# A change to a kernel

A Trainium2 kernel in raw Bass. Each change is traced through the code before it is run; then its result is given, and at the end why.

## The inputs

From the reference program:

~~~python
D_MODEL = 1024
BATCH = 1
SEQ = 512
DEPTH = 2
GRID_W = 64
D_MIX = D_MODEL
ATTN_WIDTH = D_MIX // 2
SSD_WIDTH = D_MIX - ATTN_WIDTH
HEAD_DIM = 64
N_Q_HEADS = ATTN_WIDTH // HEAD_DIM
N_KV_HEADS = 2
KV_WIDTH = N_KV_HEADS * HEAD_DIM
Q_BLOCK = 128
ROPE_THETA = 10000.0
ROPE_AXIS_DIM = HEAD_DIM // 2
SSD_HEAD_DIM = 64
SSD_HEADS = SSD_WIDTH // SSD_HEAD_DIM
SSD_GROUPS = 2
D_STATE = 128
D_CONV = 5
CONV_PAD = D_CONV // 2
CHUNK = 128
CONV_CH = SSD_WIDTH + 2 * SSD_GROUPS * D_STATE
DT_MIN = 0.001
DT_MAX = 0.1
D_IN_PROJ = ATTN_WIDTH + 2 * KV_WIDTH + SSD_WIDTH + CONV_CH + 2 * SSD_HEADS
D_FF = -(-8 * D_MODEL // (3 * 256)) * 256
EPS = 1e-6
CTX_LEN = 256
RMS_EPS = 1e-6
N_MOD = 6
SHORT_W = 3
HY_WIDTH = 512
HY_EMB = 33
HY_FF = 64
HY_FAST = 0.3
HY_SLOW = 1.5
HY_TARGET = 1e-2
HY_SHIFT = 0.05
ML_HEADS = 4
ML_HEAD_DIM = 128
ML_WIDTH = ML_HEADS * ML_HEAD_DIM
ML_CHUNK = 64
IN0_COLS = 3 * HY_WIDTH + 4 * ML_WIDTH + 4 * ML_HEADS
MLA_HEADS = 8
MLA_NOPE = 128
def setup_inputs(seed=0):
    out = dict(first_inputs(seed))
    for name, value in second_inputs(seed + 1).items():
        if name != "x":
            out[name + "_2"] = value
    return out
def setup_inputs(seed=0):
    import zlib
    import numpy as np
    out = dict(_drawn_inputs(seed))
    spreads = {}
    factors = {'q_norm_w': 8.0,
     'k_norm_w': 8.0,
     'conv_b': 3.528,
     'ssd_norm_w': 3.073,
     'norm_ffn_w': 3.036,
     'final_norm_w': 2.734,
     'ctx_2': 2.999,
     'ada_b_0_2': 2.719,
     'norm_mix_0_2': 8.0,
     'norm_ffn_0_2': 31.701,
     'hy_conv_b_2': 8.0,
     'hy_fb1_2': 8.0,
     'hy_fb2_2': 8.0,
     'hy_freq_2': 8.0,
     'ml_norm_g_2': 200.0,
     'ffn_conv_b_0_2': 49.492,
     'ada_b_1_2': 3.098,
     'norm_mix_1_2': 38.583,
     'norm_ffn_1_2': 48.178,
     'mla_q_norm_2': 47.778,
     'mla_kv_norm_2': 59.402,
     'ffn_conv_b_1_2': 64.0,
     'final_norm_2': 24.664,
     'ml_conv_w_2': 8.0,
     'ml_gate_b_2': 3.432}
    for name, (base, spread) in spreads.items():
        noise = np.random.default_rng([zlib.crc32(name.encode()), seed]).standard_normal(out[name].shape)
        drawn = base * np.exp(spread * noise) if base else spread * noise
        out[name] = jnp.asarray(drawn.astype(out[name].dtype))
    for name, factor in factors.items():
        out[name] = (out[name] * factor).astype(out[name].dtype)
    return out
~~~

## The kernel

This version passes the check below. Parts that the changes do not touch are left out, as marked.

~~~python
from contextlib import ExitStack, contextmanager
from itertools import count
import numpy as np
import concourse.bass as bass
from concourse import mybir
F32 = mybir.dt.float32
F32R = mybir.dt.float32r
ALU = mybir.AluOpType
ACT = mybir.ActivationFunctionType
AX = mybir.AxisListType
P = 128
D = 1024
KT = D // P
CTX, SEQ = 256, 512
TOK = CTX + SEQ
# ... lines 16 to 45 left out
class Ring:
# ... lines 47 to 56 left out
    def cols(self, n):
        return self.tiles[n].shape[-1]
# ... lines 59 to 76 left out
    def products(self, pe, n, outs, pairs, before=None):
# ... lines 78 to 89 left out
class Modulation:
    def __init__(self, nc, ctx, weights, out, place):
        self.w, self.out, self.tiles = weights, out, weights.shape[0]
# ... lines 93 to 98 left out
        self.ready = ctx.enter_context(nc.semaphore("conditions_ready", num=108))
# ... lines 100 to 108 left out
    def compute(self, dve):
# ... lines 110 to 113 left out
        if a < self.tiles:
# ... lines 115 to 117 left out
            dve.tensor_tensor_reduce(out=self.prod[:], in0=self.tile[:, a % 2], in1=self.cond[:, 0], scale=1.0,
                                     scalar=0.0, op0=ALU.mult, op1=ALU.add, accum_out=self.out[:, a, 0:1])
            dve.tensor_tensor_reduce(out=self.tile[:, a % 2], in0=self.tile[:, a % 2], in1=self.cond[:, 1], scale=1.0,
                                     scalar=0.0, op0=ALU.mult, op1=ALU.add,
                                     accum_out=self.out[:, a, 1:2]).then_inc(self.used, 1)
class ShiftRows:
    FIRST = 5
    COUNTS = ["row_spread", "row_copied", "up_rows_even", "up_rows_odd", "up_rows_used"]
    def __init__(self, Z, weights, shift, place):
        self.Z, self.w, self.shift, self.n = Z, weights, shift, weights.shape[0]
# ... lines 128 to 140 left out
    def compute(self, dve):
        a, self.computed = self.computed, self.computed + 1
        if 0 <= a < self.n:
# ... lines 144 to 146 left out
            dve.tensor_tensor_reduce(out=self.prod[:], in0=self.tile[:, a % 2], in1=self.row[:], scale=1.0, scalar=0.0,
                                     op0=ALU.mult, op1=ALU.add, accum_out=self.cols[:, a:a + 1]).then_inc(used, 1)
# ... lines 149 to 165 left out
class Form:
    def __init__(self, segs, cuts, base):
        self.segs, self.cuts, self.base = segs, cuts, base
# ... lines 169 to 185 left out
class Line:
# ... lines 187 to 193 left out
    def take(self, name, n):
        base = self.counts[name]
        self.counts[name] += n
        return base
# ... lines 198 to 207 left out
    def buffer(self, name, shape, offset, dtype=F32):
        return self.nc.alloc_sbuf_tensor_at(unique(name), shape, dtype, offset=self.place + offset)
    def slot(self, t, a, w):
        return self.banks[:, 2 * (t % 3):2 * (t % 3) + 2].rearrange("p b c -> p (b c)")[:, a:a + w]
    def outs(self, t, form, extra=0):
        wide = [w + extra * (n == len(form.cuts) - 1) for n, (_, w) in enumerate(form.cuts)]
        return [self.slot(t, form.base + a, w) for (a, _), w in zip(form.cuts, wide)]
# ... lines 215 to 254 left out
        self.Z, self.segs, self.after = Z, segs, after
# ... lines 256 to 260 left out
        self.before = 0
    def use(self, tiles):
        self.before = tiles
    def sums(self, pe):
        Z, S = self.Z, self.Z.K["squares"][:, self.span]
# ... lines 266 to 319 left out
class Enter(Stage):
# ... lines 321 to 327 left out
        Z, H, S = self.Z, self.H, self.Z.K["squares"]
# ... lines 329 to 339 left out
    def vector(self, dve):
        Z, H, S = self.Z, self.H, self.Z.K["squares"][:, self.span]
        for k in range(KT):
# ... lines 343 to 349 left out
            if k:
# ... lines 351 to 353 left out
                dve.tensor_tensor(S, S, self.sq[:, k % 2, self.span], ALU.add).then_inc(Z.sums_added, 1)
class Residual(Stage):
# ... lines 356 to 359 left out
        self.scaled, self.H, self.squares, self.after, self.kept, self.ada = scaled, H, squares, after, kept, ada
# ... lines 361 to 421 left out
    def vector(self, dve):
        Z, H = self.Z, self.H
        def follow(j):
# ... lines 425 to 430 left out
            if self.squares and j:
# ... lines 432 to 435 left out
                dve.tensor_tensor(S, S, self.sq[:, j % 2], ALU.add).then_inc(Z.sums_added, 1)
# ... lines 437 to 440 left out
        for j in range(self.n):
            t = self.t0 + j
            dve.wait_ge(Z.R.product, self.first + j + 1)
            for p, (a, w) in enumerate(self.segs):
                ps, x = Z.slot(t, self.form.base + self.form.at[p], w), self.x[:, j, a:a + w]
# ... lines 446 to 449 left out
                elif self.gate is None:
                    last = dve.tensor_tensor(x, ps, x, ALU.add)
                else:
                    last = dve.scalar_tensor_tensor(x, ps, self.gate(j, p), x, ALU.mult, ALU.add)
            last.then_inc(Z.evacuated, 1)
            Z.R.rest(dve, self.first + j + 2)
            if self.scaled:
                dve.wait_ge(Z.evacuated, t + 1)
                dve.tensor_tensor(self.x[:, j, self.span], self.x[:, j, self.span], self.tmp[:, j % 2, self.span],
                                  ALU.add).then_inc(Z.x_ready, 1)
# ... lines 460 to 466 left out
class Up(Stage):
# ... lines 468 to 539 left out
    def vector(self, dve):
# ... lines 541 to 571 left out
        def convolved(i):
# ... lines 573 to 576 left out
            base = self.H.form.base
            shifts = base + self.total
# ... lines 579 to 587 left out
            for p, (at, w) in enumerate(self.H.padded):
                last = dve.tensor_tensor(self.A[:, at:at + w], Z.slot(t, base + pieces[p][0], w), scale(p), ALU.mult)
# ... lines 590 to 598 left out
            dve.tensor_scalar(o, self.raw[:, lo:lo + span], taps[:, f, 1:2], bias[:, f, 0:1],
                              ALU.mult, ALU.add).then_inc(Z.conv_step, 1)
            dve.wait_ge(Z.conv_step, self.step0 + 2 * i + 1)
            dve.scalar_tensor_tensor(o, self.raw[:, lo - 1:lo - 1 + span], taps[:, f, 0:1], o,
                                     ALU.mult, ALU.add).then_inc(Z.conv_step, 1)
            dve.wait_ge(Z.conv_step, self.step0 + 2 * i + 2)
            dve.scalar_tensor_tensor(o, self.raw[:, lo + 1:lo + 1 + span], taps[:, f, 2:3], o,
                                     ALU.mult, ALU.add).then_inc(Z.conv_ready, 1)
# ... lines 607 to 611 left out
            last = dve.tensor_tensor(h[:, 0:self.total], Z.slot(t + 1, base, self.total),
# ... lines 613 to 618 left out
            for p, (at, w) in enumerate(self.H.padded):
                v, place = self.H.v[p], pieces[p][0]
                last = dve.scalar_tensor_tensor(h[:, place:place + w], h[:, place:place + w],
                                                self.rows.cols[:, 2 * f + 1:2 * f + 2] if self.rows
                                                else Z.slot(t + 1, shifts + v, 1),
                                                self.A[:, at:at + w], ALU.add, ALU.mult)
# ... lines 625 to 641 left out
class Shifted(Stage):
# ... lines 643 to 718 left out
    def vector(self, dve):
# ... lines 720 to 722 left out
        base = H.form.base
        shifts = base + H.form.total
        dve.memset(self.raw[:], 0.0).then_inc(Z.pads_zero, 1)
        self.norm.invert(dve)
        for j, (_, _, conv, _) in enumerate(self.kinds):
# ... lines 728 to 735 left out
            for p, (at, w) in enumerate(H.padded):
                a = H.tokens[p][0]
                last = dve.tensor_tensor(self.A[:, j % 2, at:at + w], Z.slot(t, base + H.pieces[p][0], w), K["rstd"][:, a:a + w],
# ... lines 739 to 751 left out
            dve.tensor_scalar(o, raw[:, lo:lo + span], self.taps[:, conv, 1:2], self.bias[:, conv, 0:1],
                              ALU.mult, ALU.add).then_inc(Z.conv_step, 1)
            dve.wait_ge(Z.conv_step, self.step0 + 2 * m + 1)
            dve.scalar_tensor_tensor(o, raw[:, lo - 1:lo - 1 + span], self.taps[:, conv, 0:1], o,
                                     ALU.mult, ALU.add).then_inc(Z.conv_step, 1)
            dve.wait_ge(Z.conv_step, self.step0 + 2 * m + 2)
            dve.scalar_tensor_tensor(o, raw[:, lo + 1:lo + 1 + span], self.taps[:, conv, 2:3], o,
                                     ALU.mult, ALU.add).then_inc(Z.conv_ready, 1)
# ... lines 760 to 785 left out
        self.after = after
# ... lines 787 to 789 left out
        self.before = tiles
# ... lines 791 to 885 left out
class Plain(Stage):
    def __init__(self, Z, tiles, rhs, form, high, low, rest=None, paired=None, also=None, after=None, home=None):
        self.also, self.after, self.home = also, after, home
# ... lines 889 to 895 left out
    def product(self, j):
        return self.Z.slot(self.t0 + j, self.form.base, self.form.total)
# ... lines 898 to 1026 left out
        self.Z, self.w, self.high, self.low, self.source, self.after = Z, w, high, low, source, after
# ... lines 1028 to 1030 left out
class Values(Stage):
# ... lines 1032 to 1084 left out
    def vector(self, dve):
# ... lines 1086 to 1097 left out
        for n, x in enumerate(self.tiles):
# ... lines 1099 to 1103 left out
            dve.tensor_tensor(x, x, self.turned, ALU.add).then_inc(on["rope_turned"], 1)
# ... lines 1105 to 1232 left out
class FirstMix(Stage):
# ... lines 1234 to 1243 left out
    def __init__(self, Z, c, layer, H, norm, h_base):
# ... lines 1245 to 1250 left out
        def buf(name, shape, dtype=F32, offset=None):
            size = int(np.prod(shape[1:])) * ROW
# ... lines 1253 to 1255 left out
            b = Z.buffer(name, shape, offset, dtype)
# ... lines 1257 to 1269 left out
        self.S = buf("states", [P, 2, 3, SEQ])
# ... lines 1271 to 1391 left out
    def tiles_vector(self, dve):
# ... lines 1393 to 1399 left out
        for j, name in enumerate(IN_TILES):
# ... lines 1401 to 1422 left out
            if 0 <= m < 8:
# ... lines 1424 to 1426 left out
                for q in range(1, 5):
                    if q > 1:
                        self.wait(dve, "tap", 3 * m + q - 1)
                    dve.scalar_tensor_tensor(o, self.raw[:, m % 2, q:q + SEQ], taps[:, m, q:q + 1], o, ALU.mult,
                                             ALU.add).then_inc(on["tap"] if q < 4 else on["conv_done"], 1)
# ... lines 1432 to 1504 left out
    def rope_vector(self, dve):
# ... lines 1506 to 1524 left out
        for d in range(2):
            last = dve.tensor_tensor(self.sel[:, 8 * d:8 * d + 8], ident[:, 32 * d:32 * d + 8],
                                     ident[:, 64 + 32 * d:72 + 32 * d], ALU.add)
# ... lines 1528 to 1531 left out
        for i in range(5):
# ... lines 1533 to 1554 left out
            dve.tensor_tensor(t2, x, t2, ALU.add).then_inc(on["roped"], 1)
# ... lines 1556 to 1911 left out
    def ssd_vector(self, dve):
# ... lines 1913 to 1919 left out
        step.step(dve.tensor_tensor(self.dt[:], raw, bias, ALU.add))
# ... lines 1921 to 1923 left out
        step.step(dve.scalar_tensor_tensor(self.dt[:], self.dt[:], 0.0, self.dta[:], ALU.max, ALU.add))
# ... lines 1925 to 1944 left out
        for i in range(2, 6):
# ... lines 1946 to 1950 left out
            dve.tensor_tensor(at, at, self.bank(BANK_AUX), ALU.add).then_inc(on["aux_free"], 1)
        def diag(h):
# ... lines 1953 to 1956 left out
            dve.tensor_tensor(self.Dg[:, h % 2], Z.banks[:, 0:2].rearrange("p d (t c) -> p d t c", t=LT),
                              self.mc[:, h % 2], ALU.add).then_inc(on["diag"], 1)
# ... lines 1959 to 1962 left out
        def skip(h):
# ... lines 1964 to 1966 left out
            dve.scalar_tensor_tensor(x, x, c("d_skip", self.layer)[r:r + 64, n:n + 1], self.bank(BANK_AUX)[r:r + 64],
                                     ALU.mult, ALU.add).then_inc(on["skipped"], 1)
# ... lines 1969 to 2001 left out
    def ssd_pool(self, pool):
# ... lines 2003 to 2024 left out
        def masked(h):
# ... lines 2026 to 2028 left out
            pool.tensor_tensor(self.mc[:, h % 2], masks, by, ALU.add).then_inc(on["masked"], 1)
# ... lines 2030 to 2053 left out
class Gates:
    AT = 16
    COUNTS = ["gates_in", "gates_step", "gates_abs", "gates_exp", "gates_log", "gate_rows", "gate_cols", "gate_cols_copied"]
    def __init__(self, Z, X):
        self.Z, self.G = Z, X[:, 4]
# ... lines 2059 to 2092 left out
    def vector(self, dve, j):
        Z, on = self.Z, self.Z.mix
        if j == self.AT + 1:
# ... lines 2096 to 2098 left out
            self.chain.step(dve.tensor_copy(self.t, self.G[64:128]))
            dve.scalar_tensor_tensor(self.u, self.t, -1.0, self.t, ALU.mult, ALU.max).then_inc(on["gates_abs"], 1)
        if j == self.AT + 2:
            dve.wait_ge(on["gates_log"], 1)
            self.chain.step(dve.scalar_tensor_tensor(self.t, self.t, 0.0, self.u, ALU.min, ALU.subtract))
            self.scans(dve, self.b, self.one, self.t, ALU.mult, ALU.add)
        if j == self.AT + 3:
            self.chain.step(dve.tensor_tensor(self.a, self.G[0:64], self.b, ALU.subtract))
            self.scans(dve, self.M, self.a, self.a, ALU.max, ALU.max)
        if j == self.AT + 4:
            self.chain.step(dve.tensor_tensor(self.em, self.M, self.b, ALU.add))
# ... lines 2110 to 2114 left out
class Cells(Stage):
# ... lines 2116 to 2124 left out
    def __init__(self, Z, c, gates, project, hy, qk, og, X, dram):
# ... lines 2126 to 2130 left out
        def buf(name, shape, dtype=F32):
            b = Z.buffer(name, shape, at[0], dtype)
            at[0] += -(-int(np.prod(shape[1:])) * ROW // LINE) * LINE
            return b
        self.S = buf("scores", [P, 6, TOK])
# ... lines 2136 to 2193 left out
        for seg in (1, 0):
# ... lines 2195 to 2264 left out
        Mb, S, Dc = self.Mb, self.S, self.Dc
# ... lines 2266 to 2317 left out
    def vector(self, dve):
        Z, on, K = self.Z, self.Z.mix, self.Z.K
        Mb, S, Dc, Pw, dn, vt, hy = self.Mb, self.S, self.Dc, self.Pw, self.dn, self.vt, self.hy
        chain = Chain(dve, on["cells_step"])
        def mask(q):
# ... lines 2323 to 2328 left out
            dve.scalar_tensor_tensor(self.exponents[:, q % 2], Mb[:, n % 2, j * P:(j + 1) * P],
                                     self.gates.acol[:, j, r:r + 1], K["mask_f"] if d == 0 else K["mask_b"],
                                     ALU.add, ALU.add).then_inc(on["cell_masked"], 1)
        def quotient(n):
# ... lines 2333 to 2343 left out
            if d:
                dve.wait_ge(on["cells_out"], n + 1)
                chain.step(dve.tensor_tensor(self.tokens(h), self.tokens(h), self.part[:], ALU.add))
        def mean(h):
            dve.wait_ge(on["cell_squares"], h + 1)
            dve.tensor_reduce(self.sq[:, h], self.X[:, h].rearrange("p (i c) -> p i c", i=6), AX.X,
                              ALU.add).then_inc(on["cell_means"], 1)
# ... lines 2351 to 2356 left out
                                                                                      i=3)).then_inc(on["v_cells_copied"], 1)
            if h == 1:
                mask(0)
        for n, (h, d) in enumerate(self.RUNS):
            for m, j in enumerate(self.ORDER[d]):
                q = 6 * n + m
                if d == 0:
                    last = [k for k, (g, t, _) in enumerate(self.SCORES) if (g, t) == (h, j)][-1]
                    dve.wait_ge(on["cell_scores_copied"], last + 1)
                if q + 1 < 48:
                    mask(q + 1)
                dve.wait_ge(on["cell_decays"], q + 1)
                if q >= 2:
                    dve.wait_ge(on["cell_weights_used"], q - 1)
                for a, w in self.spans(d, j):
                    last = dve.tensor_tensor(Pw[:, m % 2, a:a + w], Dc[:, m % 2, a:a + w], S[:, j, a:a + w], ALU.mult)
                last.then_inc(on["cell_weights"], 1)
                if m == 1 and n:
                    quotient(n - 1)
                if m == 4 and d == 0:
                    x = hy[:, 8 + h]
                    dve.tensor_tensor(x, x, hy[:, 4 + h], ALU.mult).then_inc(on["hyena_gated"], 1)
                if m == 5 and d == 0 and h:
                    mean(h - 1)
        def inverse(n, heads):
            dve.wait_ge(on["cell_root"], n)
            dve.reciprocal(self.sq[:, heads], self.sq[:, heads]).then_inc(on["cell_inverse"], 1)
            dve.wait_ge(on["cell_inverse"], n)
        def normed(h):
            x = self.X[:, 4 + h].rearrange("p (i c) -> p i c", i=6)
            dve.tensor_tensor(x, x, self.sq[:, h].unsqueeze(2).broadcast_to([P, 6, P]),
                              ALU.mult).then_inc(on["cells_normed"], 1)
        def gated(h):
            dve.wait_ge(on["cells_turned"], h + 1)
            dve.scalar_tensor_tensor(self.X[:, 4 + h].rearrange("p (b t) -> p b t", b=2), self.turned(h)[:, :, 0:3 * P],
                                     self.c("ml_norm")[:, h:h + 1], self.og[:, h].rearrange("p (b t) -> p b t", b=2),
                                     ALU.mult, ALU.mult).then_inc(on["cells_gated"], 1)
        quotient(7)
        inverse(1, slice(0, 3))
        normed(0)
        mean(3)
        normed(1)
        normed(2)
        gated(0)
        inverse(2, slice(3, 4))
        normed(3)
        for h in range(1, 4):
            gated(h)
HYENA_DFT, HYENA_TOKENS = 49664, 81344
def hyena_early(nc, base):
    def over(name, shape, offset):
        return nc.alloc_sbuf_tensor_at(unique(name), shape, F32, offset=base + offset)
    dft = [over("ctx_dft", [P, 2, 2, P], HYENA_DFT), over("dft", [P, 2, 4, 2 * P], HYENA_DFT + 4 * P * ROW)]
    tokens = [over("ctx_g_tokens", [P, 2, SEQ], HYENA_TOKENS + 4 * SEQ * ROW),
              over("g_tokens", [P, 4, SEQ], HYENA_TOKENS)]
    return dft, tokens
def hyena(nc, K, c, hy, dram, mixed, high, low, base, end, early):
    HALVES_OF = [(0, CTX), (CTX, SEQ)]
    ORDER = [(1, 0), (1, 1), (0, 0)]
    with ExitStack() as ctx:
        def over(name, shape, offset):
            return nc.alloc_sbuf_tensor_at(unique(name), shape, F32, offset=offset)
        at = [base + 12 * TOK * ROW]
        def sb(name, shape):
            offset = at[0]
            at[0] += int(np.prod(shape[1:])) * ROW
            return over(name, shape, offset)
        fw = sb("filter_w", [64, 2 * SEQ + 64 + 64])
        hid = sb("filter_hidden", [64, TOK])
        last_row = sb("first_hidden_column", [64, 2, P])
        dc0 = sb("ctx_filter_decay", [P, 2, SEQ])
        assert at[0] == base + HYENA_DFT
        F, gt = early
        at[0] += 10 * P * 2 * ROW
        fl0 = sb("ctx_filters", [P, 2, 2, SEQ])
        dc_at = at[0]
        dc = [dc0, sb("filter_decay", [P, 4, SEQ])]
        I = [sb("ctx_idft", [P, 2, 1, 2, P])]
        turns_by = sb("bias_diagonals", [P, 4, P])
        assert at[0] <= base + HYENA_TOKENS
# ... lines 2437 to 2442 stand in the diff
        ab = sb("products", [P, 2, 2, 2, SEQ])
        assert at[0] <= end
        u, r, first = (over(name, [64, TOK], ab_at + n * TOK * ROW)
                       for n, name in enumerate(("angle", "turns", "first_hidden")))
        fwc = over("filter_w_combined", [64, 2, SEQ], ab_at + 4 * TOK * ROW)
        spare = mixed[:, 0:4].rearrange("p n t -> p (n t)")
        made = [spare[:, (4 + n) * SEQ:(5 + n) * SEQ] for n in range(2)]
        odd = [spare[:, 2 * SEQ * n:2 * SEQ * (n + 1)].rearrange("p (q w) -> p q w", q=2) for n in range(2)]
        pt = ctx.enter_context(nc.psum_tensor(unique("hyena_ps"), [P, 4, 2, 512], F32))
        with stage(nc, "mlp_in", "decay_in", "inverse_in", "mlp_ready", "mlp_read", "angle_ready",
                   "sine_ready", "even_ready", "odd_ready", "odd_copied", "even_read",
                   "weights_combined", "columns_zero", "columns_ready", "bias_turned", "filters_ready", "shaped", "spectrum", "y_ready", "left", "left_hi", "left_lo", "dve_step") as (
                block, mlp_in, decay_in, inverse_in, mlp_ready, mlp_read, angle_ready,
                sine_ready, even_ready, odd_ready, odd_copied, even_read,
                weights_combined, columns_zero, columns_ready, bias_turned, filters_ready, shaped, spectrum, y_ready, left, left_hi, left_lo, dve_step):
            @block.sync
            def _(sp):
                sp.dma_start(fw[:], dram["filter_w"]).then_inc(mlp_in, 16)
                for seg in (1, 0):
                    sp.dma_start(dc[seg][:], dram[f"decay{seg}"]).then_inc(decay_in, 16)
                for seg in (1, 0):
                    sp.dma_start(I[seg][:], dram[f"idft{seg}"]).then_inc(inverse_in, 16)
                sp.wait_ge(inverse_in, 32)
            @block.tensor
            def _(pe):
                def mlp(n, slot):
                    for seg, (a, w) in enumerate(SEGS):
                        lhs, x = (K["consts"][0:33, 4, 0:64], K["rstd"][0:33, a:a + w]) if n == 0 else (K["consts"][0:64, 4, 64:P], first[:, a:a + w])
                        mm = pe.matmul(pt[0:64, slot, seg, 0:w], lhs, x, start=True, stop=True)
                    mm.then_inc(mlp_ready, 1)
                def half(slot, p, seg, k, data, ready):
                    S = 1 + seg
                    for q in range(2):
                        for s in range(S):
                            mm = pe.matmul(pt[:, slot, q], F[seg][:, q, p * S + s, k * P:(k + 1) * P],
                                           data(q, p * S + s), start=s == 0, stop=s == S - 1)
                    mm.then_inc(ready, 1)
                def filters(slot, seg, p, s):
                    t0 = HALVES_OF[seg][0] + 2 * P * s + p
                    first_row = p == 0 and s == 0
                    for q in range(2):
                        mm = pe.matmul(pt[:, slot, q], hid[:, t0:t0 + 2 * P - 1:2], fwc[:, q], start=True,
                                       stop=not first_row)
                        if first_row:
                            mm = pe.matmul(pt[:, slot, q], last_row[:, seg], fw[:, 128 + SEQ:128 + 2 * SEQ], start=False,
                                           stop=True)
                    mm.then_inc(filters_ready, 1)
                g = lambda seg: (lambda q, t: gt[seg][:, t])
# ... lines 2491 to 2533 stand in the diff
                    for p in range(2):
                        if k == 0:
                            pe.matmul(out[:, p * L2:(p + 1) * L2], turns_by[:, m],
                                      hy[:, 8 + m, a + p:a + p + 2 * L2 - 1:2], start=p == 0 or not seg, stop=False)
                        for q in range(2):
                            mm = pe.matmul(out[:, p * L2:(p + 1) * L2], data[:, p, q, m * P:(m + 1) * P],
                                           I[seg][:, q, k, p], start=False, stop=k == seg and q == 1 and (p == 1 or not seg))
                    return mm
                long = lambda m: pt[:, 3 * (m // 2), m % 2]
                short = lambda m: pt[:, 2, m // 2, (m % 2) * CTX:(m % 2 + 1) * CTX]
                pe.wait_ge(bias_turned, 4)
                pe.wait_ge(spectrum, 1)
                pe.wait_ge(odd_copied, 6)
                for m in range(4):
                    mm = back(short(m), 0, m, 0, cg[2])
# ... lines 2549 to 2555 stand in the diff
                for m in range(4):
                    back(long(m), 1, m, 1, cg[1]).then_inc(y_ready, 1)
            LEAVES = [(seg, m) for seg in (0, 1) for m in range(4)]
            def by_parity(x, seg):
                a, L = HALVES_OF[seg]
                return x[:, a:a + L].rearrange("p (t r) -> p r t", r=2)
            def parts(x, seg):
                return x[:, 0:HALVES_OF[seg][1]].rearrange("p (r t) -> p r t", r=2)
            @block.scalar
            def _(act):
                def sine(n, out):
                    act.wait_ge(angle_ready, n + 1)
                    act.activation(out, u[:], ACT.Sin).then_inc(sine_ready, 1)
                def odds(n, slot):
                    act.wait_ge(odd_ready, n + 1)
                    if n >= 2:
                        act.wait_ge(even_read, n - 1)
                    act.activation(odd[n % 2], pt[:, slot], ACT.Copy).then_inc(odd_copied, 1)
                sine(0, first[:])
                for m in range(4):
# ... lines 2576 to 2595 stand in the diff
            @block.vector
            def _(dve):
                chain = Chain(dve, dve_step)
                MAGIC, INV = 12582912.0, float(np.float32(1 / (2 * np.pi)))
                HI = 6.28125
                MID = float(np.float32(2 * np.pi - HI))
                LO = float(2 * np.pi - HI - MID)
                def angle(n, slot):
                    dve.wait_ge(mlp_ready, n + 1)
                    if n:
                        dve.wait_ge(sine_ready, n)
                    for seg, (a, w) in enumerate(SEGS):
                        last = dve.tensor_scalar(u[:, a:a + w], pt[0:64, slot, seg, 0:w], c("filter_b")[0:64, n:n + 1],
                                                 c("filter_freq")[0:64, 0:1], ALU.add, ALU.mult)
                    last.then_inc(mlp_read, 1)
                    dve.wait_ge(mlp_read, n + 1)
                    chain.step(dve.tensor_scalar(r[:], u[:], INV, MAGIC, ALU.mult, ALU.add))
                    chain.step(dve.tensor_scalar(r[:], r[:], MAGIC, None, ALU.subtract))
                    for part in (HI, MID, LO):
                        chain.step(dve.scalar_tensor_tensor(u[:], r[:], -part, u[:], ALU.mult, ALU.add))
                    dve.tensor_scalar(u[:], u[:], 3.1415925, -3.1415925, ALU.min, ALU.max).then_inc(angle_ready, 1)
                def combine(n, slot, out):
                    dve.wait_ge(even_ready, n + 1)
                    dve.wait_ge(odd_copied, n + 1)
                    dve.tensor_tensor(out[:, 0], pt[:, slot], odd[n % 2], ALU.add)
                    dve.tensor_tensor(out[:, 1], pt[:, slot], odd[n % 2], ALU.subtract).then_inc(even_read, 1)
                def shape(n, slot, seg, t):
# ... lines 2623 to 2634 stand in the diff
                    dve.tensor_tensor(G[:, 1], ab[:, :, 0, 0], ab[:, :, 1, 0], ALU.subtract).then_inc(spectrum, 1)
                def leave(n, y):
                    seg, m = LEAVES[n]
                    if n >= 2:
                        dve.wait_ge(left_lo, 4 + n - 1)
                    dve.tensor_tensor(parts(made[n % 2], seg), parts(y, seg), by_parity(hy[:, m], seg),
                                      ALU.mult).then_inc(left, 1)
                def rest(n):
                    seg, m = LEAVES[n]
                    dve.wait_ge(left_hi, 4 + n + 1)
                    dve.tensor_tensor(by_parity(low[0][:, m], seg), parts(made[n % 2], seg),
                                      by_parity(high[:, 4 + m], seg).bitcast(F32), ALU.subtract).then_inc(left_lo, 1)
                dve.memset(last_row[:], 0.0).then_inc(columns_zero, 1)
                angle(0, 0)
                dve.wait_ge(mlp_in, 16)
# ... lines 2650 to 2675 stand in the diff
                    leave(n, pt[:, 3 * (m // 2), m % 2] if seg else pt[:, 2, m // 2, (m % 2) * CTX:(m % 2 + 1) * CTX])
                    if n:
                        rest(n - 1)
                rest(len(LEAVES) - 1)
class Mla:
    def __init__(self, Z, nc, K, c, dram):
        self.nc, self.K = nc, K
        at = lambda name, shape, offset, dtype=F32: Z.buffer(name, shape, offset, dtype)
        self.base = Z.place
        self.kv = [at("kv_latents", [P, 2, TOK], 2 * TOK * ROW * n, F32R) for n in range(2)]
        first = 4 * TOK * ROW
        self.q = [at("q_latents", [P, 3, SEQ], first + 3 * SEQ * ROW * n, F32R) for n in range(2)]
        raw_at = first + 6 * SEQ * ROW
        self.raw = at("down", [P, 5, TOK], raw_at)
        self.vt = at("v_tokens", [P, 6, D], first)
        kr_at = raw_at + 5 * TOK * ROW
        assert first + 6 * D * ROW <= kr_at
        self.kr = at("rope_keys", [P, TOK], kr_at)
        w_at = -(-(kr_at + TOK * ROW) // PHASE) * PHASE
        self.w = [at(name, [P, 2, D], w_at + 2 * D * ROW * n, dtype)
                  for n, (name, dtype) in enumerate((("w_v", F32), ("w_v_hi", F32R), ("w_v_lo", F32R)))]
        self.kl = at("keys_lo", [P, KT, TOK], w_at, F32R)
        top = w_at + KT * TOK * ROW
        self.kv_squares = at("kv_squares", [P, 2, TOK], top)
        self.q_squares = at("q_squares", [P, 3, SEQ], top + 2 * TOK * ROW)
        assert top + 2 * TOK * ROW + 3 * SEQ * ROW <= Z.raw_at
        self.Hm = [at("mixed", [P, KT, SEQ], top + KT * SEQ * ROW * n, F32R) for n in range(2)]
        top += 2 * KT * SEQ * ROW
        self.qs = at("stacked_queries", [P, 8, SEQ], top, F32R)
        top += 8 * SEQ * ROW
        self.krh, self.krl = (at(name, [P, TOK], top + TOK * ROW * n, F32R)
                              for n, name in enumerate(("rope_keys_hi", "rope_keys_lo")))
        top += 2 * TOK * ROW
        self.qr = at("rope_queries", [P, 4, SEQ], top)
        self.turned = at("turned", [P, SEQ], top + 4 * SEQ * ROW)
        self.turned_at = Z.place + top
        assert top + 2 * 6 * SEQ * ROW <= Z.end and top + 5 * SEQ * ROW <= Z.end
        self.kh = nc.alloc_sbuf_tensor_at("keys_hi", [P, KT, TOK], F32R, offset=K["x_at"])
        self.latents = Latents(Z, c, self.raw, self.kv, self.q, self.kv_squares, self.q_squares)
    def stages(self, Z, dram, down):
        own, both = form_of(SEGS[1:]), form_of(SEGS)
        weights = ValueWeights(Z, *self.w, dram["mla_uv"], down.first + 1)
        uq = Plain(Z, 12, own.operand(self.q), own, lambda j: self.Hm[0][:, j], lambda j: self.Hm[1][:, j], self.qr, 8,
                   also=weights, after=self.latents.q_ready)
        values = Values(Z, weights, self.latents, self.vt, self.qr, self.kr[:], self.qs, self.krh[:], self.krl[:],
                        self.turned[:], uq.t0 + 8, down.out0 + 6)
        uk = Plain(Z, 8, both.operand(self.kv), both, lambda j: self.kh[:, j], lambda j: self.kl[:, j],
                   home=lambda act: act.wait_ge(Z.kept, 16))
        return weights, uq, values, uk
    def attend(self):
        def parts(h, q0):
            qh, ql = (x[:, h, q0:q0 + P] for x in self.Hm)
            kh, kl, qs = self.kh[:, h], self.kl[:, h], self.qs[:, h, q0:q0 + P]
            return [(qh, kh), (qh, kl), (ql, kh), (qs, self.krh), (qs, self.krl)]
        attention(self.nc, self.K, 8, TOK, self.latents.q_cols, parts,
                  lambda h, t: self.vt[:, t, h * P:(h + 1) * P], P, lambda h: [x[:, h] for x in self.Hm],
                  self.base, self.turned_at)
HY_T, OG_T, MQ_T, MK_T, MV_T = 0, 12, 16, 20, 24
CONSTS = ["ident", "ones", "ones64", "swap", "le", "ge", "gt", "lt", "mask_f", "mask_b"]
ROW = 4
ROOM = 784
LINE = 64
PHASE = 256
def weight_tiles(ins):
    out = []
    def take(w):
        out.extend(w[n] for n in range(w.shape[0]))
    def feed_forward(up, down):
        for half in range(2):
            take(up[half * 2 * HALF:(half + 1) * 2 * HALF])
            take(down[:, :, half * UNIT:(half + 1) * UNIT])
    for n in "01":
        take(ins[f"w_in{n}"])
        take(ins[f"w_out{n}"])
        feed_forward(ins[f"w_up{n}"], ins[f"w_down{n}"])
    take(ins["w_in2"])
    take(ins["w_out20"])
    feed_forward(ins["w_up20"], ins["w_down20"])
    take(ins["mla_down"])
    take(ins["mla_uq"])
# ... lines 2756 to 2759 left out
class Places:
    def __init__(self, nc):
        self.base = (nc.sbuf_base + PHASE - 1) // PHASE * PHASE
        self.size = nc.sbuf_usable_end // PHASE * PHASE - self.base
    def line(self, nc, K, R, high, M=None, mix=()):
        return self.arrange(Line(nc, K, R, self.base, M, mix), high)
# ... lines 2766 to 2773 left out
def pair_at(nc, name, shape, offset):
    size = shape[1] * shape[2] * ROW
    return (nc.alloc_sbuf_tensor_at(unique(name + "_hi"), shape, F32R, offset=offset),
            nc.alloc_sbuf_tensor_at(unique(name + "_lo"), shape, F32R, offset=offset + size))
# ... lines 2778 to 2789 left out
def feed_forward(Z, nc, X, H, norm, h_base, segs, conv=None, gate=None, H2=None, ada=False, down_ada=False,
# ... lines 2791 to 2794 left out
    for half in range(2):
        up = Up(Z, half * HALF, H, hid, norm if half == 0 else None, h_base if half == 0 else None, conv, ada, rows)
        hidden = lambda pe, k, up=up: pe.wait_ge(Z.hidden_split, up.split0 + k + 1)
        down = Residual(Z, KT, rhs, X, segs, gate, scaled=conv is None, H=H2 if half else None, squares=bool(half),
                        after=hidden, ada=down_ada and not half, twice=twice if half else None,
                        shifts=shifts if half else None)
        out += [up, *(last if half else ()), down]
# ... lines 2802 to 2846 left out
class Finish(Stage):
    def __init__(self, Z, c, raw, gains, fine_gain):
        self.Z, self.c, self.raw, self.gains, self.fine_gain = Z, c, raw, gains, fine_gain
    def vector(self, dve):
# ... lines 2851 to 2853 left out
        for layer in range(2):
            mod = self.raw[:, layer * 6 * KT:(layer + 1) * 6 * KT]
            for v in range(2):
                chain.step(dve.tensor_tensor(mod[:, :, v], mod[:, :, v], c("ada_b", layer), ALU.add))
            for s, name in ((1, "norm_mix2"), (4, "norm_ffn2")):
                for v in range(2):
                    o = self.gains[layer][:, s // 4, :, v]
                    chain.step(dve.tensor_scalar(o, mod[:, s * KT:s * KT + KT, v], 1.0, None, ALU.add))
                    chain.step(dve.tensor_tensor(o, o, c(name, layer), ALU.mult))
        chain.step(dve.tensor_tensor(self.fine_gain, self.gains[0][:, 0, :, 0], c("final_norm_w"), ALU.mult))
def build(nc, ins, places, out, stop=None):
    K = {"stop": stop}
    with ExitStack() as ctx:
        def sb(name, shape):
            return ctx.enter_context(nc.sbuf_tensor(name, shape, F32))
# ... lines 2869 to 2872 left out
        V = sb("vectors", list(ins["vectors"].shape))
# ... lines 2874 to 2902 left out
        M = Modulation(nc, ctx, ins["ada"], mod, spots.base + 2 * HALF * SEQ * ROW)
# ... lines 2904 to 2952 left out
        with nc.sbuf_tensor("held_hyena", [P, 12 * TOK], F32):
            mixed_hi, mixed_lo, cells_lo = (
                nc.alloc_sbuf_tensor_at(unique(name), [P, n, TOK], F32R, offset=spots.base + at * TOK * ROW)
                for name, n, at in (("mixed_hi", KT, 12), ("mixed_lo", 4, 20), ("cells_lo", 4, 4)))
            hyena(nc, K, c, hy, ins, X, mixed_hi, (mixed_lo, cells_lo), spots.base, spots.base + spots.size, cells.early)
# ... lines 2958 to 2991 left out
def tiled(w):
    k, n = w.shape
# ... lines 2994 to 2996 left out
def on_partitions(v):
    v = v.reshape(-1, v.shape[-1])
    return v.T.reshape(-1, P, v.shape[0]).transpose(1, 0, 2).reshape(P, -1)
def padded(v):
    out = np.zeros((P,) + v.shape[1:], np.float32)
    out[:v.shape[0]] = v
# ... lines 3003 to 3025 left out
    for seg, (_, L) in enumerate(SEGS):
# ... lines 3027 to 3033 left out
        S = L // (2 * P)
# ... lines 3035 to 3044 left out
def lay_out(i):
# ... lines 3046 to 3114 left out
    for name, v in vec.items():
        places[name] = (at, v.shape[1])
        at += v.shape[1]
    a["vectors"] = np.concatenate(list(vec.values()), axis=1)
    return {k: np.ascontiguousarray(v) for k, v in a.items()}, places
def kernel(**inputs):
# ... lines 3121 to 3124 left out
    ins = {name: nc.dram_tensor(f"in_{name}", a.shape, F32, kind="ExternalInput").ap()
# ... lines 3126 to 3132 left out
~~~

## The check

Each version is built for the chip and then run in the instruction-level simulator with its race detector on. The run must end, and the outputs must be finite and agree with the reference within bounds. A version can fail by a data race, a semaphore race, a deadlock, NaN or inf, wrong values, a read of memory that it has not written, or a refusal by the build. The simulator fills memory that was never written with NaN and refuses most reads of bytes that still belong to an earlier tile.

## Change 1, to the kernel above

~~~diff
--- before.py
+++ after.py
@@ -2437,6 +2437,7 @@
         at[0] = base + HYENA_TOKENS
         fl = [fl0, sb("filters", [P, 2, 4, SEQ])]
         cf = over("f_combined", [P, 2, 2, SEQ], dc_at)
+        short_f = over("ctx_f_combined", [P, 2, 2, SEQ], base + 4 * TOK * ROW)
         I.append(sb("idft", [P, 2, 2, 2, 2 * P]))
         cg = [sb("g_combined", [P, 2, 2, SEQ]) for _ in ORDER]
         ab_at = at[0]
@@ -2491,43 +2492,42 @@
                 f = lambda seg: (lambda q, t: fl[seg][:, q, t])
                 mlp(0, 0)
                 half(1, 1, 1, 0, g(1), odd_ready)
+                pe.wait_ge(mlp_read, 1)
+                half(0, 0, 1, 0, g(1), even_ready)
                 pe.wait_ge(sine_ready, 1)
                 mlp(1, 2)
-                half(0, 0, 1, 0, g(1), even_ready)
-                half(3, 0, 1, 1, g(1), even_ready)
+                half(3, 0, 0, 0, g(0), even_ready)
+                pe.wait_ge(odd_copied, 1)
+                half(1, 1, 0, 0, g(0), odd_ready)
                 pe.wait_ge(even_read, 1)
                 half(0, 1, 1, 1, g(1), odd_ready)
-                pe.wait_ge(odd_copied, 1)
-                half(1, 0, 0, 0, g(0), even_ready)
                 pe.wait_ge(mlp_read, 2)
-                half(2, 1, 0, 0, g(0), odd_ready)
                 pe.wait_ge(sine_ready, 2)
                 pe.wait_ge(weights_combined, 2)
+                pe.wait_ge(columns_ready, 1)
+                filters(2, 0, 0, 0)
                 pe.wait_ge(even_read, 2)
-                pe.wait_ge(columns_ready, 1)
-                filters(3, 0, 0, 0)
+                filters(3, 0, 1, 0)
                 pe.wait_ge(odd_copied, 2)
-                filters(0, 0, 1, 0)
+                half(1, 0, 1, 1, g(1), even_ready)
+                pe.wait_ge(shaped, 1)
+                half(2, 0, 0, 0, f(0), even_ready)
+                pe.wait_ge(shaped, 2)
+                pe.wait_ge(odd_copied, 3)
+                half(0, 1, 0, 0, f(0), odd_ready)
+                filters(3, 1, 0, 0)
                 pe.wait_ge(even_read, 3)
-                filters(1, 1, 0, 0)
-                pe.wait_ge(odd_copied, 3)
-                filters(2, 1, 0, 1)
-                pe.wait_ge(shaped, 1)
-                filters(3, 1, 1, 0)
-                pe.wait_ge(shaped, 2)
+                filters(1, 1, 0, 1)
+                pe.wait_ge(even_read, 4)
+                filters(2, 1, 1, 0)
+                pe.wait_ge(odd_copied, 4)
                 filters(0, 1, 1, 1)
-                pe.wait_ge(shaped, 3)
-                half(1, 0, 0, 0, f(0), even_ready)
                 pe.wait_ge(shaped, 4)
-                half(2, 1, 0, 0, f(0), odd_ready)
-                pe.wait_ge(shaped, 5)
                 half(3, 0, 1, 0, f(1), even_ready)
                 pe.wait_ge(shaped, 6)
-                half(0, 1, 1, 0, f(1), odd_ready)
-                pe.wait_ge(even_read, 4)
-                half(1, 0, 1, 1, f(1), even_ready)
-                pe.wait_ge(odd_copied, 4)
-                half(2, 1, 1, 1, f(1), odd_ready)
+                half(1, 1, 1, 0, f(1), odd_ready)
+                half(2, 0, 1, 1, f(1), even_ready)
+                half(0, 1, 1, 1, f(1), odd_ready)
                 pe.wait_ge(inverse_in, 32)
                 def back(out, seg, m, k, data):
                     a, L2 = HALVES_OF[seg][0], HALVES_OF[seg][1] // 2
@@ -2549,7 +2549,7 @@
                 mm.then_inc(y_ready, 1)
                 pe.wait_ge(spectrum, 2)
                 pe.wait_ge(even_read, 5)
-                pe.wait_ge(odd_copied, 5)
+                pe.wait_ge(odd_copied, 6)
                 for m in range(4):
                     back(long(m), 1, m, 0, cg[0])
                 pe.wait_ge(spectrum, 3)
@@ -2576,20 +2576,20 @@
                     act.activation(turns_by[:, m], K["ident"], ACT.Copy,
                                    scale=c("hy_bias")[:, m:m + 1]).then_inc(bias_turned, 1)
                 odds(0, 1)
+                odds(1, 1)
                 sine(1, hid[:])
                 act.wait_ge(sine_ready, 2)
                 act.wait_ge(columns_zero, 1)
                 act.activation(last_row[:, 0, 0:1], hid[:, 0:1], ACT.Copy, scale=-1.0)
                 act.activation(last_row[:, 1, 0:1], hid[:, CTX:CTX + 1], ACT.Copy,
                                scale=-1.0).then_inc(columns_ready, 1)
-                odds(1, 0)
-                odds(2, 2)
+                odds(2, 0)
+                odds(3, 0)
+                odds(4, 1)
                 act.wait_ge(shaped, 6)
                 for m in range(4, 8):
                     act.activation(high[:, m - 4], mixed[:, m], ACT.Copy).then_inc(left_hi, 1)
-                odds(3, 2)
-                odds(4, 0)
-                odds(5, 2)
+                odds(5, 0)
                 for n, (seg, m) in enumerate(LEAVES):
                     act.wait_ge(left, n + 1)
                     act.activation(by_parity(high[:, 4 + m], seg), parts(made[n % 2], seg), ACT.Copy).then_inc(left_hi, 1)
@@ -2623,12 +2623,14 @@
                     dve.wait_ge(filters_ready, n + 1)
                     dve.tensor_tensor(fl[seg][:, :, t], pt[:, slot], dc[seg][:, t].unsqueeze(1).broadcast_to([P, 2, SEQ]),
                                       ALU.mult).then_inc(shaped, 1)
-                def multiply(n, unit):
+                def multiply(n, unit, cf):
                     G = cg[unit]
                     dve.wait_ge(even_read, 4 + n)
                     dve.tensor_tensor(ab[:, 0], G[:], cf[:], ALU.mult)
                     dve.tensor_tensor(ab[:, 1, :, 0], G[:, :, 1], cf[:, :, 0], ALU.mult)
                     chain.step(dve.tensor_tensor(ab[:, 1, :, 1], G[:, :, 0], cf[:, :, 1], ALU.mult))
+                def add(n, unit):
+                    G = cg[unit]
                     dve.tensor_tensor(ab[:, 0, :, 0], ab[:, 0, :, 0], ab[:, 0, :, 1], ALU.add)
                     chain.step(dve.tensor_tensor(ab[:, 1, :, 0], ab[:, 1, :, 0], ab[:, 1, :, 1], ALU.subtract))
                     dve.tensor_tensor(G[:, 0], ab[:, :, 0, 0], ab[:, :, 1, 0], ALU.add)
@@ -2650,26 +2652,32 @@
                 dve.tensor_tensor(fwc[:, 0], fw[:, 128:128 + SEQ], fw[:, 128 + SEQ:], ALU.add).then_inc(weights_combined, 1)
                 dve.tensor_tensor(fwc[:, 1], fw[:, 128 + SEQ:], fw[:, 128:128 + SEQ],
                                   ALU.subtract).then_inc(weights_combined, 1)
+                combine(0, 0, cg[0])
                 angle(1, 2)
-                combine(0, 0, cg[0])
-                combine(1, 3, cg[1])
-                combine(2, 1, cg[2])
+                combine(1, 3, cg[2])
                 dve.wait_ge(decay_in, 32)
-                for n, (slot, seg, t) in enumerate(((3, 0, 0), (0, 0, 1), (1, 1, 0), (2, 1, 1), (3, 1, 2), (0, 1, 3))):
-                    shape(n, slot, seg, t)
+                shape(0, 2, 0, 0)
+                shape(1, 3, 0, 1)
+                combine(2, 1, cg[1])
+                combine(3, 2, short_f)
+                shape(2, 3, 1, 0)
+                shape(3, 1, 1, 1)
+                multiply(0, 2, short_f)
+                shape(4, 2, 1, 2)
+                shape(5, 0, 1, 3)
+                dve.wait_ge(shaped, 6)
+                add(0, 2)
+                combine(4, 3, cf)
+                multiply(1, 0, cf)
+                add(1, 0)
+                dve.wait_ge(spectrum, 2)
+                combine(5, 2, cf)
+                multiply(2, 1, cf)
+                add(2, 1)
                 for m in range(4):
                     dve.wait_ge(left_hi, m + 1)
                     dve.tensor_tensor(low[1][:, m], mixed[:, 4 + m], high[:, m].bitcast(F32),
                                       ALU.subtract).then_inc(left_lo, 1)
-                dve.wait_ge(shaped, 6)
-                combine(3, 1, cf)
-                multiply(0, 2)
-                dve.wait_ge(spectrum, 1)
-                combine(4, 3, cf)
-                multiply(1, 0)
-                dve.wait_ge(spectrum, 2)
-                combine(5, 1, cf)
-                multiply(2, 1)
                 dve.wait_ge(spectrum, 3)
                 for n, (seg, m) in enumerate(LEAVES):
                     dve.wait_ge(y_ready, n - 2 if seg else 1)
~~~

### Trace

1. Hunks in order.
 - Allocation: `short_f`, 8192 bytes at `base + 4 * TOK * ROW`.
 - PE: reorders `half` and `filters` over `pt` slots 0 to 3 (two banks each), with new waits on `mlp_read`, `even_read`, `odd_copied` and `shaped`.
 - PE tail: the long inverse waits for `odd_copied` 6 instead of 5.
 - ACT: new `odds` order and slots (1, 1, 0, 0, 1, 0).
 - DVE: `multiply` takes `cf` and is split from `add`.
 - DVE body: combines, shapes, multiplies and adds are interleaved.

2. Address map relative to `base`, since many tensors overlay.
 - `at` starts at 12·768·4 = 36864. `fw` takes 4608, `hid` 3072, `last_row` 1024 and `dc0` 4096, ending at 49664, which is HYENA_DFT.
 - The DFT takes 10240 (to 59904), and `fl0` 8192 (to 68096, which is `dc_at`).
 - `dc[1]` takes 8192 (to 76288); `cf` lies exactly on it.
 - `fl[1]` is 81344..97728, `I[1]` runs to 105920, and three `cg` of 8192 run to 130496, which is `ab_at`.
 - `ab` is 16384 bytes from `ab_at`. `u`, `r` and `first` lie at +0, +3072 and +6144. `fwc` lies at +4·TOK·ROW = +12288 and is 4096 bytes, so it covers +12288..+16384.

3. `short_f` covers 12288..20480. `cells_lo`, which is `low[1]`, starts at 4·TOK·ROW = 12288 too. Does `low[1]` overwrite it early? `multiply(0, 2, short_f)` is its last reader; the `low[1]` writes come after `add(2, 1)` on DVE, with `chain.step` and `wait_ge(spectrum, 2)` between. Its writer is `combine(3, 2, short_f)`. The `hy` tiles used here are `hy[:, m]` and `hy[:, 8 + m]`; where `hy` sits is not printed. No fault is visible.

4. PE front, run by hand.
 - `mlp(0,0)` fills slot 0. The new `wait_ge(mlp_read, 1)` precedes `half(0,0,1,0)` (even_ready 1).
 - `mlp(1,2)` fills slot 2; slot 3 gets even 2.
 - `odd_copied` 1 frees slot 1 for odd 2; `even_read` 1 frees slot 0 for odd 3.
 - `mlp_read` 2 frees slot 2 for filter 1; `even_read` 2 frees slot 3 for filter 2.
 - `odd_copied` 2 frees slot 1 for even 3.
 - `shaped` 1 frees slot 2 for even 4 (`fl0`). Does even 4 need both `fl0` tiles? With seg 0, p = 0, S = 1 it reads tile 0 only, written by shape 0. Odd 4 reads tile 1 after `shaped` 2. Both are satisfied.

5. Is there a deadlock? ACT takes odds 0 and 1 before `sine(1)`. Odd 2 needs only `odd_copied` 1 and `sine_ready` 1, both earlier. DVE runs `combine(0)` and then `angle(1)`, needing even 1, odd copy 1 and mlp 2. `odds(3,0)` needs odd_ready 4, after `shaped` 2, which DVE reaches after combine 1. `odds(4,1)` needs odd_ready 5, after `shaped` 6; DVE's shapes 2 to 5 need filters 3 to 6, which need `even_read` 3, 4 and `odd_copied` 4. No cycle appears.

6. `fl[1]` overlays `g_tokens` (81344..89536) and `ctx_g_tokens` (89536..93632). Can shape 2 write before the last g read? `combine(2, 1, cg[1])` first waits for even_ready 3, raised by the last g half on PE, and precedes `shape(2, 3, 1, 0)`. This one closes. `cf` over `dc[1]` also closes: `combine(4, 3, cf)` follows `dve.wait_ge(shaped, 6)`.

7. The moved `multiply(0, 2, short_f)` stands before shapes 4 and 5. It writes `ab[:, 1, :, 0]`, at +8192..+10240 and +12288..+14336. Its third product writes `ab[:, 1, :, 1]`, at +10240..+12288 and +14336..+16384. The second ranges are exactly `fwc[:, 0]` and `fwc[:, 1]`, on partitions 0 to 63. Are all `fwc` readers finished?
 - `filters(2,1,1,0)` (fifth) and `filters(0,1,1,1)` (sixth) read `fwc[:, q]` as rhs.
 - PE releases them on `even_read` 4 and `odd_copied` 4.
 - DVE before the multiply waits for `even_read` 4 and, through `shape(3, 1, 1, 1)`, `filters_ready` 4. Nothing waits for 5 or 6; those waits belong to shapes 4 and 5, after the multiply.
 So DVE's writes and PE's reads of `fwc` are unordered. The old order put every multiply behind `wait_ge(shaped, 6)`; now that wait stands only before `add(0, 2)`, after the damage. This is a write-after-read race. On a typical schedule the PE may finish first, but no semaphore says so.

8. Slots in the tail: even 5 is in slot 3, odd 5 in slot 1, even 6 in slot 2, odd 6 in slot 0. Their entry is covered by `shaped` 4 and 6. What of the exit? The short inverse writes `pt[:, 2, m // 2, ...]`, slot 2, after `bias_turned` 4, `spectrum` 1 and `odd_copied` 6. Formerly slot 2 held odd 6, so `odd_copied` 6 guarded it. Now slot 2 holds even 6, read by DVE in `combine(5, 2, cf)`, whose completion is `even_read` 6. PE never waits for `even_read` 6 before the short `back`.

9. Timing of that pair: `combine(5, 2, cf)` sits behind `wait_ge(spectrum, 2)`, hence behind all of `multiply(1, 0, cf)` and `add(1, 0)`. PE needs only `spectrum` 1 and `odd_copied` 6. `odds(5,0)` waits for `even_read` 4 and odd_ready 6 and follows ACT's high copies, none of which depends on combine 5. So PE writes banks 4 and 5 while, or before, DVE reads them. The PSUM page requires guarding by bank and quadrant; here nothing orders TensorE's write against VectorE's read. If PE gets there first, combine 5 also reads inverse sums in place of the spectrum.

10. The long inverse: slot 0 held odd 6 (`odd_copied` 6) and slot 3 held even 5 (`even_read` 5). Both waits are present, so the changed count is right. ACT's `odd` buffers: odds n waits for `even_read` n−1, which frees `odd[n % 2]`. The `cg` units match the combines (`cg[2]` short, `cg[0]` and `cg[1]` long) and `back`'s use. Operands are ordinary SBUF and PSUM accesses, legal for DVE.

11. Weighing: two unordered pairs stand. The `fwc`/`ab` overlay in step 7 is met first in program order; the slot 2 pair in step 8 follows. Neither depends on left-out lines. Wrong values could follow from the second, but the race detector should meet an unordered access first. The forecast is a data race.

Verdict before the run: it fails with a data race (chance of passing: 3 in 100).

### Result

The version failed with a data race.

~~~text
RaceCondition: Single-core race (core 0)
WRITE(products_153_15489) without proper synchronization with prior op READ(filter_w_combined_157_15493) which is PE instruction #7473, but this WRITE is only synchronized with PE instructions through #7470.
Prior Instruction I-15563 :  PE Matmult wait:S[odd_copied]>=4 out=[dt.float32@hyena_ps_158_set:[[4096, 128], [1, 512]]] in=[dt.float32@filter_w_combined_157_15493_set:[[1024, 64], [1, 512]], dt.float32@filter_hidden_139_15475_set+513:[[768, 64], [2, 128]]] start_tensor_calc=True stop_tensor_calc=True tile_size=(64, 128) tile_position=(0, 0) 
Current Instruction I-15770 : DVE TensorTensor out=[dt.float32@products_153_15489_set+2048:[[4096, 128], [1024, 2], [1, 512]]] in=[dt.float32@g_combined_152_15488_set+512:[[2048, 128], [1024, 2], [1, 512]], dt.float32@ctx_f_combined_148_15484_set:[[2048, 128], [1024, 2], [1, 512]]] op=AluOpType.mult 
~~~

## Trying a fix

Step 7 found it: write `products` I-15770, the second product of `multiply(0, 2, short_f)`, is synchronized through PE #7470, while filter Matmult #7473 (I-15563, after `odd_copied` 4) reads `fwc`. The slot 2 pair of steps 8 and 9 is mended too.

~~~diff
--- before.py
+++ after.py
@@ -2526,6 +2526,6 @@
                 half(3, 0, 1, 0, f(1), even_ready)
                 pe.wait_ge(shaped, 6)
-                half(1, 1, 1, 0, f(1), odd_ready)
-                half(2, 0, 1, 1, f(1), even_ready)
+                half(2, 1, 1, 0, f(1), odd_ready)
+                half(1, 0, 1, 1, f(1), even_ready)
                 half(0, 1, 1, 1, f(1), odd_ready)
                 pe.wait_ge(inverse_in, 32)
@@ -2586,5 +2586,5 @@
                 odds(2, 0)
                 odds(3, 0)
-                odds(4, 1)
+                odds(4, 2)
                 act.wait_ge(shaped, 6)
                 for m in range(4, 8):
@@ -2663,4 +2663,5 @@
                 shape(2, 3, 1, 0)
                 shape(3, 1, 1, 1)
+                dve.wait_ge(filters_ready, 6)
                 multiply(0, 2, short_f)
                 shape(4, 2, 1, 2)
@@ -2672,5 +2673,5 @@
                 add(1, 0)
                 dve.wait_ge(spectrum, 2)
-                combine(5, 2, cf)
+                combine(5, 1, cf)
                 multiply(2, 1, cf)
                 add(2, 1)
~~~

`filters_ready` 6 follows the last `fwc` read; filters 5 and 6 need only `even_read` 4 and `odd_copied` 4, so no cycle arises. With the fifth odd half in slot 2 and the sixth even half in slot 1, `odd_copied` 6 guards slots 0 and 2, `even_read` 5 guards slot 3, and no inverse writes slot 1. `shaped` 6 frees slots 1 and 2 on entry. The remaining risk is `short_f` over left-out users of its bytes. Chance of passing: 88 in 100.

The patched version passed the check.

The run confirms that the patched version passes; it was not run on a chip. The patch cures both pairs: one by a wait, one by moving two halves to other slots. The wait gives up the overlap of `multiply(0, 2, short_f)` with filters 5 and 6, its first product included, though that one touches no byte of `fwc`. The order of the change stays. The slot hunks were not tested alone.

## Why change 1 failed

The rule is the Trainium skill's overview: unsynchronised engines on the same memory are a real hazard. Before the change, `dve.wait_ge(shaped, 6)` stood ahead of every multiply and so covered all six filters. For slot 2, the skill's PSUM page asks for a guard by bank and quadrant; there the last odd half and `odd_copied` 6 gave it. A chip could read overwritten weights, depending on timing (not run).

The trace in hindsight. The forecast of a data race was right. Step 7 decided it: "Nothing waits for 5 or 6" matches the instruction pair reported. The byte map of step 2 holds when recounted, from 49664 and 130496 to `fwc` at +12288.

The second fault, steps 8 and 9, was not reached by the first run. By the code it was real: PE's short `back` writes slot 2 without waiting for `combine(5, 2, cf)`. The patched version lacks it: the fifth odd half is in slot 2, guarded by `odd_copied` 6, and the last even half is in slot 1, which `back` never writes. No run showed this fault by itself. Step 3 left the place of `hy` open, on unprinted lines; the patched version keeps `short_f` where it was and passed.

To carry over. When a write to an overlaid scratch buffer is moved ahead of a wait, list every tensor sharing its bytes and check that the waits still ahead of it cover the last read and the last write of each, here the reads of all six filters and not just four.
